# A change to a kernel

A Trainium2 kernel in raw Bass. Each change is traced through the code before it is run; then its result is given, and at the end why.

## The inputs

From the reference program:

~~~python
D_MODEL = 1024
BATCH = 1
SEQ = 256
DEPTH = 1
MEM_LEN = 256
ATT_HEADS = 8
ATT_HEAD_DIM = 64
ATT_WIDTH = ATT_HEADS * ATT_HEAD_DIM
MOBA_BLOCK = 256
MOBA_TOPK = 3
QUERY_CHUNK = 32
REL_BUCKETS = 32
REL_MAX_DIST = 128
CONV_WIDTH = D_MODEL // 2
CONV_K = 3
XATT_HEADS = 4
XATT_HEAD_DIM = 128
XATT_WIDTH = XATT_HEADS * XATT_HEAD_DIM
N_BRANCH = 3
N_EXPERTS = 32
TOP_K = 4
D_EXPERT = D_MODEL
SWIGLU_LIMIT = 7.0
SWIGLU_ALPHA = 1.702
ROUTE_BLOCK = 128
EPS = 1e-5
NEG = -1e30
IN_COLS = 3 * ATT_WIDTH + 3 * CONV_WIDTH + XATT_WIDTH + N_BRANCH * D_MODEL
kernel_name = "hybrid_moba_shortconv_xattn_moe"
_drawn_inputs = setup_inputs
def setup_inputs(seed: int = 0) -> dict:
    key = jax.random.key(seed)
    ks = jax.random.split(key, 24)
    f32 = jnp.float32
    L = DEPTH
    def nrm(k, shape, fan_in):
        return jax.random.normal(k, shape, f32) * (fan_in ** -0.5)
    def gain(k, shape):
        return 1.0 + 0.05 * jax.random.normal(k, shape, f32)
    return {
        "x": jax.random.normal(ks[0], (BATCH, SEQ, D_MODEL), f32),
        "mem": jax.random.normal(ks[1], (BATCH, MEM_LEN, D_MODEL), f32),
        "rel_bias": 0.3 * jax.random.normal(ks[2], (REL_BUCKETS, ATT_HEADS), f32),
        "norm_mix_g": gain(ks[3], (L, D_MODEL)),
        "w_in": nrm(ks[4], (L, D_MODEL, IN_COLS), D_MODEL),
        "b_gate": 0.1 * jax.random.normal(ks[5], (L, N_BRANCH, D_MODEL), f32),
        "conv_w": nrm(ks[6], (L, CONV_K, CONV_WIDTH), CONV_K),
        "norm_mem_g": gain(ks[7], (L, D_MODEL)),
        "w_mem_kv": nrm(ks[8], (L, D_MODEL, 2 * XATT_WIDTH), D_MODEL),
        "w_br_att": nrm(ks[9], (L, ATT_WIDTH, D_MODEL), ATT_WIDTH),
        "w_br_conv": nrm(ks[10], (L, CONV_WIDTH, D_MODEL), CONV_WIDTH),
        "w_br_xatt": nrm(ks[11], (L, XATT_WIDTH, D_MODEL), XATT_WIDTH),
        "w_out": nrm(ks[12], (L, D_MODEL, D_MODEL), D_MODEL),
        "norm_ffn_g": gain(ks[13], (L, D_MODEL)),
        "w_router": nrm(ks[14], (L, D_MODEL, N_EXPERTS), D_MODEL),
        "b_router": 0.01 * jax.random.normal(ks[15], (L, N_EXPERTS), f32),
        "w_gu": nrm(ks[16], (L, N_EXPERTS, D_MODEL, 2 * D_EXPERT), D_MODEL),
        "b_gu": 0.01 * jax.random.normal(ks[17], (L, N_EXPERTS, 2 * D_EXPERT), f32),
        "w_down": nrm(ks[18], (L, N_EXPERTS, D_EXPERT, D_MODEL), D_EXPERT),
        "b_down": 0.01 * jax.random.normal(ks[19], (L, N_EXPERTS, D_MODEL), f32),
        "norm_final_g": gain(ks[20], (D_MODEL,)),
    }
def setup_inputs(seed=0):
    import zlib
    import numpy as np
    out = dict(_drawn_inputs(seed))
    spreads = {}
    factors = {'norm_mem_g': 3.748, 'b_router': 3.136, 'b_gu': 8.0, 'b_down': 8.0}
    for name, (base, spread) in spreads.items():
        noise = np.random.default_rng([zlib.crc32(name.encode()), seed]).standard_normal(out[name].shape)
        drawn = base * np.exp(spread * noise) if base else spread * noise
        out[name] = __import__('jax').numpy.asarray(drawn.astype(out[name].dtype))
    for name, factor in factors.items():
        out[name] = (out[name] * factor).astype(out[name].dtype)
    return out
~~~

## The kernel

This version passes the check below. Parts that the changes do not touch are left out, as marked.

~~~python
import concourse.bass as bass
from concourse import mybir
import numpy as np
import math
from contextlib import ExitStack
P = 128
D = 1024
S = 256
M = 256
ATT_H, ATT_D = 8, 64
X_H, X_D = 4, 128
CONV = 512
E = 32
# ... lines 14 to 16 left out
EPS = 1e-5
# ... lines 18 to 21 left out
KC = D // P
TT = S // P
SLOTS = 64
PASSES = S // SLOTS
STEPS = PASSES * E
TOEP = 3 * P - 1
RING = 16
PIECE = 2048
# ... lines 30 to 34 left out
GROUPS = [(b, w, half) for b, w in BRANCHES for half in range(2)]
N_PROJ = len(PROJ)
FIRST_HEAD = N_PROJ - ATT_H
N_MIX = N_PROJ + 3 * len(GROUPS) + 4
# ... lines 39 to 41 left out
LAST_PIECE_SLOT = 12
def merged_tile(n):
    return GROUPS[n // 2][2] * 4 + (n % 2) * 2
def mixer_slot(p):
    return LAST_PIECE_SLOT if p == N_MIX - 1 else (p + 1 - (N_MIX - MIX_RING)) % MIX_RING
def mixer_loads(p):
    return sum(mixer_slot(q) == mixer_slot(p) for q in range(p + 1))
# ... lines 49 to 58 left out
    return DOWN_RUNS.get(e, ((0, 2), (2, 2)))
def up_landed(e, c):
# ... lines 61 to 66 stand in the diff
    c = np.zeros((P, C_KEPT), np.float32)
    r = np.arange(P)
    c[:, C_ID:C_ID + P] = np.eye(P)
    c[:, C_TRI:C_TRI + P] = np.triu(np.ones((P, P)), 1)
    c[:, C_SLOT:C_SLOT + P] = np.tile(np.arange(1, SLOTS + 1), 2)[None]
    c[:, C_HALF:C_HALF + P] = (r[:, None] % (2 * E) // E) == (r[None] // SLOTS)
# ... lines 73 to 89 left out
def build(nc, a, out, scratch, ctx):
# ... lines 91 to 97 left out
    def sb(name, shape, dt=fp32):
        return nc.alloc_sbuf_tensor(name, shape, dt)
# ... lines 100 to 106 left out
    ring = region("ring", [P, RING, PIECE])
    dring = region("dring", [P, DRING, PIECE])
    region_x = region("region_x", [P, 2048])
    region_h = region("region_h", [P, 2048])
    region_r = region("region_r", [P, 6152])
# ... lines 112 to 114 left out
    y_parts = sb("y_parts", [P, 1024], fp32r)
    consts = sb("consts", [P, C_KEPT])
    counting = sb("counting", [P, 2, P], mybir.dt.bfloat16)
    mask = nc.alloc_sbuf_tensor_at("mask", [P, TT, E], mybir.dt.bfloat16,
# ... lines 119 to 124 stand in the diff
    ident = consts[:, C_ID:C_ID + P]
    before = consts[:, C_TRI:C_TRI + P]
# ... lines 127 to 132 left out
    top, negtop, sums = stats[:, 0], stats[:, 1], stats[:, 2]
    w_high = [rounded(f"w_high{n}", [P, PIECE], "ring", (13 + n) * PIECE) for n in range(3)]
    w_low = [rounded(f"w_low{n}", [P, PIECE], "ring", n * PIECE) for n in range(LAST_PIECE_SLOT + 1)]
# ... lines 136 to 147 left out
    mem_nat = region_x[:, :].rearrange("p (t d) -> p t d", t=TT)
# ... lines 149 to 152 left out
    x2 = mem_nat
    x_nat = region_h[:, :].rearrange("p (t d) -> p t d", t=TT)
# ... lines 155 to 157 left out
    h2 = x_nat
# ... lines 159 to 162 left out
    bias = region_r[:, 0:2048].rearrange("p (h k) -> p h k", h=ATT_H)[:, :, ::-1]
# ... lines 164 to 168 left out
    vx = ring[:, 12, 1024:2048].rearrange("p (t c) -> p t c", t=TT)
    sig = [region_r[:, 5128 + 512 * n:5640 + 512 * n] for n in range(2)]
    rows = region_r[0:60, 5128:5256]
    table_hot = region_r[0:BUCKETS + 1, 5256:5264 + TOEP]
    table, hot = table_hot[:, 0:ATT_H], table_hot[:, ATT_H:]
# ... lines 174 to 180 stand in the diff
    hid = region_r[:, 1536:2048]
    hidT = region_r[:, 3072:3584]
# ... lines 183 to 191 left out
    wexp = region_r[:, 4356:4356 + 2 * (STEPS + 1)].rearrange("p (t s) -> p t s", t=TT)
    gat = region_r[:, 0:TT * 2 * SLOTS].rearrange("p (t s) -> p t s", t=TT)
    sca = region_r[:, 4740:4740 + TT * P].rearrange("p (t s) -> p t s", t=TT)
    w_slot = region_r[:, 6132:6133]
    g_fours = region_r[:, 6140:6148]
# ... lines 197 to 200 left out
    gain_out = ring[:, 8, 0:D]
    others = region_r[:, 3072:3136].rearrange("p (t e) -> p t e", t=TT)
# ... lines 203 to 209 stand in the diff
    def sem(name):
# ... lines 211 to 216 stand in the diff
    table_in, rows_in, bias_in, scratch_out = sem("table_in"), sem("rows_in"), sem("bias_in"), sem("scratch_out")
    x_again_in, b_gu_in, b_down_in, router_in = sem("x_again_in"), sem("b_gu_in"), sem("b_down_in"), sem("router_in")
    final_gain_in, out_done, g_fours_in = sem("final_gain_in"), sem("out_done"), sem("g_fours_in")
    piece_in = [sem(f"piece_in{n}") for n in range(RING)]
    down_in = [sem(f"down_in{n}") for n in range(DRING)]
    pieces_used, downs_used = sem("pieces_used"), sem("downs_used")
    cols_done, dist_done = sem("cols_done"), sem("dist_done")
    hT_done, scores_done = sem("hT_done"), sem("scores_done")
# ... lines 225 to 230 stand in the diff
    w_high_ready, w_low_ready = sem("w_high_ready"), sem("w_low_ready")
    gained, act_high, hT_parts = sem("gained"), sem("act_high"), sem("hT_parts")
    conv_high, conv_parts, y_att_high_ready = sem("conv_high"), sem("conv_parts"), sem("y_att_high_ready")
    merged_high_ready, merged_parts = sem("merged_high_ready"), sem("merged_parts")
    x_rstd_ready = sem("x_rstd_ready")
    cols_sb, dist_sb, mean_done, normed = sem("cols_sb"), sem("dist_sb"), sem("mean_done"), sem("normed")
# ... lines 237 to 240 left out
    best_ready, mask_sb, weights_sb, wexpT_sb = sem("best_ready"), sem("mask_sb"), sem("weights_sb"), sem("wexpT_sb")
    passes_ready = sem("passes_ready")
    gat_ready, sca_ready, sel_ready, xg_sb = sem("gat_ready"), sem("sca_ready"), sem("sel_ready"), sem("xg_sb")
# ... lines 244 to 250 stand in the diff
    y_att_sb, gates_sb, router_exp = sem("y_att_sb"), sem("gates_sb"), sem("router_exp")
# ... lines 252 to 254 left out
    def _(sp):
        def mixer_piece(p, src, chunks):
            if p >= MIX_RING:
                sp.wait_ge(pieces_used, p - MIX_RING + 1)
            q = mixer_slot(p)
            sp.dma_start(ring[:, q, :].rearrange("p (c n) -> p c n", c=chunks), src).then_inc(piece_in[q], 16)
# ... lines 261 to 266 left out
        first = ring[:, mixer_slot(0), :].rearrange("p (c n) -> p c n", c=KC)
# ... lines 268 to 280 left out
        for b, name, half in GROUPS:
# ... lines 282 to 305 left out
        def expert_down(expert, uses, runs):
            for j, n in runs:
                sp.wait_ge(downs_used, uses + j + n - 1)
                down_slots(expert, j, n)
        sp.wait_ge(pieces_used, N_PROJ + 12)
        down_slots(0, 2, 1)
        for c, n in up_runs(1):
            sp.wait_ge(pieces_used, N_MIX - MIX_RING + c + n - 1)
# ... lines 314 to 319 left out
        sp.wait_ge(pieces_used, N_MIX)
# ... lines 321 to 326 stand in the diff
        expert_down(1, 1, down_runs(1))
        expert_up(4, 8, N_MIX + 2 * KC + 1, up_runs(4))
        expert_down(2, 5, down_runs(2))
        expert_up(5, 0, N_MIX + 3 * KC + 1, up_runs(5))
# ... lines 331 to 338 left out
        def half_up(expert, h):
            sp.wait_ge(pieces_used, ups + expert * KC + 4 * h + 3)
# ... lines 341 to 348 left out
        for expert in range(E - 5, E - 2):
            half_up(expert, 0)
# ... lines 351 to 358 stand in the diff
        for j in range(DRING - 1):
            sp.wait_ge(downs_used, downs + (E - 1) * DRING + j)
            down_slots(E - 1, j, 1)
        sp.wait_ge(downs_used, downs + (E - 1) * DRING + (DRING - 1))
        last_rows = a["w_down"][0, E - 1, 512:1024, :].rearrange("(p k) n -> p k n", k=4)
# ... lines 364 to 374 stand in the diff
        pool.wait_ge(dist_sb, 1)
# ... lines 376 to 382 left out
        pool.dma_start(b_rt, a["b_router"].broadcast_to([P, E])).then_inc(router_in, 16)
        pool.dma_start(g_fours.rearrange("p (m k) -> p m k", k=4),
                       bass.AP(a["rows"].tensor, 16 * P, [[4, P], [512, 2], [1, 4]])).then_inc(g_fours_in, 16)
    @block.scalar
    def _(act):
        act.dma_start(rows, a["rows"]).then_inc(rows_in, 16)
        act.dma_start(table_hot, a["table_hot"]).then_inc(table_in, 16)
        act.wait_ge(mean_done, 1)
        act.activation(norm[:, 0, 4:6], norm[:, 0, 2:4], ACT.Sqrt)
# ... lines 392 to 399 stand in the diff
            q = mixer_slot(p)
            act.wait_ge(piece_in[q], 16 * mixer_loads(p))
            if p >= 3:
                act.wait_ge(pieces_used, p - 2)
            act.activation(w_high[p % 3][:, :], ring[:, q, :], ACT.Copy).then_inc(w_high_ready, 1)
        def act_high_part(u, src, dst):
            act.wait_ge(gained, u + 1)
            t, half = u % 4 // 2, u % 2
            cut = (slice(None), slice(4 * half, 4 * half + 4), slice(t * P, (t + 1) * P))
            act.activation(dst[cut], src[cut], ACT.Copy).then_inc(act_high, 1)
        def w_high_half_part(half, ready):
            cut = slice(half * 1024, half * 1024 + 1024)
            act.activation(w_high[0][:, cut], ring[:, mixer_slot(0), cut], ACT.Copy).then_inc(ready, 1)
# ... lines 413 to 416 left out
        act_high_part(2, memT, memT_high)
# ... lines 418 to 435 stand in the diff
            if hh < ATT_H:
                for n, cut in enumerate((slice(0, 256), slice(256, 384))):
                    last = act.activation(pr[:, cut], pr[:, cut], ACT.Exp, bias=negtop[:, hh, n:n + 1],
                                          accum_out=sums[:, hh, n:n + 1])
            else:
                act.wait_ge(probsT_done, hh - 1)
                for n in range(TT):
                    cut = slice(n * 256, n * 256 + 256)
                    last = act.activation(pr[:, cut], bank[2 + hh % 2][:, cut], ACT.Exp,
                                          bias=negtop[:, hh, n:n + 1], scale=X_D ** -0.5,
                                          accum_out=sums[:, hh, n:n + 1])
# ... lines 447 to 495 left out
        for g in range(len(GROUPS)):
# ... lines 497 to 501 left out
            w_high_part(p + 4)
            heads(ATT_H + 2 * g + 1)
            merged_high_part(2 * g)
            w_high_part(p + 5)
# ... lines 506 to 512 stand in the diff
        for u in range(2):
            act.wait_ge(x2T_done, u + 1)
            act.activation(x2T[:, 4 * u:4 * u + 4, 0:P], bank[6 + u][:, :].rearrange("p (c t) -> p c t", c=4), ACT.Copy)\
                .then_inc(x2T_copied, 1)
        act.wait_ge(x2_sb, 4)
        act.wait_ge(sq_done, TT + 1)
# ... lines 519 to 521 left out
        for m in range(2):
            cut = slice(m * 512, m * 512 + 512)
# ... lines 524 to 532 left out
        more = act.value_load(more_i32[0:1, 0:1], min_val=0, max_val=PASSES - 1)
# ... lines 534 to 539 left out
        def slots(s, ps):
            act.wait_ge(scaT_done, s + 1)
            act.wait_ge(y_ready, s + 1)
            act.activation(unused, ps[:, 0:TT * P], ACT.Copy, accum_out=w_slot).then_inc(w_slot_ready, 1)
        def weighted_high(s, ps):
            act.wait_ge(downs_used, (s + 1) * DRING)
            act.wait_ge(w_slot_ready, s + 1)
            act.activation(y_parts[0:64, 0:512], ps[0:64, :], ACT.Copy, scale=w_slot[0:64, :]).then_inc(y_high, 1)
            act.activation(y_parts[64:128, 512:1024], ps[64:128, :], ACT.Copy, scale=w_slot[64:128, :])\
                .then_inc(y_high, 1)
        def one_expert(s):
            hidden(s)
            slots(s, y_ps)
            sigmoid_of(s + 1)
            weighted_high(s, y_ps)
# ... lines 555 to 568 stand in the diff
        act.wait_ge(downs_used, (s + 2) * DRING)
        act.wait_ge(w_slot_ready, s + 2)
# ... lines 571 to 590 stand in the diff
        steps = [0]
        def link(ins):
# ... lines 593 to 606 stand in the diff
                ins.then_inc(h2_scale_ready, 1)
                dve.wait_ge(h2_scale_ready, 1)
            elif n == 1:
                ins.then_inc(x_rstd_ready, 1)
            else:
                link(ins)
        def with_gain(ps, gain, dst, half, t, done):
            g4 = gain[:, 4 * half:4 * half + 4].unsqueeze(2).broadcast_to([P, 4, P])
            dve.tensor_tensor(dst[:, 4 * half:4 * half + 4, t * P:(t + 1) * P],
                              ps[:, :].rearrange("p (c t) -> p c t", c=4), g4, ALU.mult).then_inc(done, 1)
        dve.wait_ge(cols_done, 1)
        dve.tensor_copy(cols[:, :], bank[2][:, 0:60]).then_inc(cols_sb, 1)
        def act_low_part(u, src, high, low):
            dve.wait_ge(act_high, u + 1)
            t, half = u % 4 // 2, u % 2
            cut = (slice(None), slice(4 * half, 4 * half + 4), slice(t * P, (t + 1) * P))
            dve.tensor_tensor(low[cut], src[cut], high[cut].bitcast(fp32), ALU.subtract).then_inc(hT_parts, 1)
        def w_low_part(p):
            if p >= N_MIX:
                return
            q = mixer_slot(p)
            dve.wait_ge(w_high_ready, p + 1)
            dve.tensor_tensor(w_low[q][:, :], ring[:, q, :], w_high[p % 3][:, :].bitcast(fp32), ALU.subtract)\
                .then_inc(w_low_ready, 1)
# ... lines 631 to 633 left out
        def w_low_half_part(half, high, low):
            cut = slice(half * 1024, half * 1024 + 1024)
            dve.wait_ge(high, 1)
            dve.tensor_tensor(w_low[mixer_slot(0)][:, cut], ring[:, mixer_slot(0), cut], w_high[0][:, cut].bitcast(fp32),
                              ALU.subtract).then_inc(low, 1)
# ... lines 639 to 645 left out
        first_gain(3)
# ... lines 647 to 658 stand in the diff
            ps = bank[u % 2][:, :].rearrange("p (k t) -> p k t", k=2)
            name, col = PROJ[u]
            if name == "w_mem_kv":
# ... lines 662 to 666 left out
                if j < 2:
                    ins = dve.tensor_tensor(kx[:, 2 * j:2 * j + 2, :], ps,
# ... lines 669 to 679 left out
            elif col >= CU:
                k = (col - CU) // P
                dve.wait_ge(proj_sb, u - 1)
                ins = dve.tensor_tensor(z[:, k:k + 2, 2:], ps, z[:, k:k + 2, 2:], ALU.mult)
# ... lines 684 to 686 left out
            else:
                k = (col - CB) // P
                ins = dve.tensor_tensor(y_conv[:, k:k + 2, :], ps, y_conv[:, k:k + 2, :], ALU.mult)
# ... lines 690 to 698 left out
        def head_top(hh):
            dve.wait_ge(scores_done, hh + 1)
            ps, pr = bank[2 + hh % 2], probs[hh % 2]
            if hh < ATT_H:
# ... lines 703 to 712 left out
                scale = 1.0
            else:
                link(dve.tensor_reduce(top[:, hh, :], ps[:, :].rearrange("p (t k) -> p t k", t=TT), AX.X, ALU.max))
                scale = X_D ** -0.5
# ... lines 717 to 725 left out
        def pv_low(hh):
# ... lines 727 to 729 left out
            high, low, k = (y_att_high, y_att_low, hh // 2) if hh < ATT_H else (y_x_high, y_x_low, hh - ATT_H)
# ... lines 731 to 738 left out
        def conv_low(k):
            dve.wait_ge(conv_high, k // 2 + 1)
            dve.tensor_tensor(y_conv_low[:, k:k + 2, :], y_conv[:, k:k + 2, :],
                              y_conv_high[:, k:k + 2, :].bitcast(fp32), ALU.subtract).then_inc(conv_parts, 1)
        projection(0)
        w_low_part(2)
        dve.wait_ge(ident_in, 16)
# ... lines 746 to 751 stand in the diff
            heads_before(p - FIRST_HEAD)
# ... lines 753 to 825 left out
        for t in range(TT):
            for half in range(2):
                if 2 * t + half < 3:
                    dve.wait_ge(mixed_done, 2 * t + half + 1)
                else:
                    dve.wait_ge(pieces_used, N_MIX)
                cut = slice(half * 512, half * 512 + 512)
                dve.tensor_tensor(x2[:, t, cut], bank[2 + 2 * t + half][:, :], x_again[:, t, cut], ALU.add).then_inc(x2_sb, 1)
# ... lines 834 to 836 left out
                .then_inc(x2T_sb, 1)
# ... lines 838 to 844 stand in the diff
                                            ALU.mult, ALU.add)
        link(last)
        dve.max(best[:, 0, :], logit[:, 0, :])
        link(dve.max(best[:, 1, :], logit[:, 1, :]))
        link(dve.memset(best[:, :, TOPK:], -3.4e38))
# ... lines 850 to 852 left out
        dve.tensor_scalar(small[:, 0:2], best[:, :, 0], -1.0, None, ALU.mult).then_inc(best_ready, 1)
# ... lines 854 to 863 left out
        def gathered_half(ps, n, half):
            dve.tensor_tensor(xg[n][:, 4 * half:4 * half + 4, :], ps[:, :].rearrange("p (c s) -> p c s", c=4),
                              g_fours[:, 4 * half:4 * half + 4].unsqueeze(2).broadcast_to([P, 4, 2 * SLOTS]), ALU.mult)\
                .then_inc(xg_sb, 1)
        def scatter_matrix(s):
            for t in range(TT):
# ... lines 870 to 896 stand in the diff
        link(dve.tensor_reduce(small[:, 2:4], elog, AX.X, ALU.add))
        link(dve.reciprocal(small[:, 4:6], small[:, 2:4]))
        for t in range(TT):
            dve.tensor_scalar(wexp[:, t, 0:STEPS].rearrange("p (b e) -> p b e", b=PASSES),
                              elog[:, t, :].unsqueeze(1).broadcast_to([P, PASSES, E]), small[:, 4 + t:5 + t], None, ALU.mult)
# ... lines 902 to 909 stand in the diff
            dve.wait_ge(pieces_used, (s + 1) * KC + N_MIX)
# ... lines 911 to 914 left out
            dve.scalar_tensor_tensor(hid, hid, 1.0, g_sb, ALU.add, ALU.mult).then_inc(hid_half, 1)
            dve.wait_ge(hid_half, s + 1)
            dve.wait_ge(sig_ready, s + 1)
            dve.tensor_tensor(hid_by_row, hid_fours, sg_fours, ALU.mult).then_inc(hid_ready, 1)
# ... lines 919 to 947 left out
        dve.wait_ge(gathered, 2)
# ... lines 949 to 951 left out
        more = dve.value_load(more_i32[0:1, 0:1], min_val=0, max_val=PASSES - 1)
        with dve.Fori(0, more * (E // 4) + (E // 4 - 1)) as i:
            expert_steps(i, False)
        expert_steps(more * (E // 4) + (E // 4 - 1), True)
        s = more * E + (E - 1)
        dve.wait_ge(w_slot_ready, s + 1)
        dve.tensor_scalar(last_scaT.rearrange("p t s -> p (t s)"), lin_ps[:, 0:TT * P], 0.0, None, ALU.not_equal)\
            .then_inc(scaT_sb, 1)
# ... lines 960 to 987 stand in the diff
                ins = mm(dst, lhsT[l][at_l], rhs[r][at_r], start=first and n == 0, stop=last and n == 2)
            return ins
        def transposed(src, u, out_bank, done):
            t, half = u // 2, u % 2
            for c in range(4):
                last = transpose(out_bank[:, c * P:(c + 1) * P], src[:, t, (4 * half + c) * P:(4 * half + c + 1) * P], ident)
# ... lines 994 to 1006 left out
        def first_projection():
            high, low = [w.rearrange("p (c n) -> p c n", c=KC) for w in (w_high[0][:, :], w_low[mixer_slot(0)][:, :])]
            for k in range(2):
                dst, cut = bank[0][:, k * 256:k * 256 + 256], slice(k * P, k * P + P)
                for half in range(2):
                    cs = range(4 * half, 4 * half + 4)
                    if k == 0:
                        pe.wait_ge((w_high_half, w_high_ready)[half], 1)
# ... lines 1015 to 1020 left out
                    if k == 0:
                        pe.wait_ge((w_low_half, w_low_ready)[half], 1)
                    for c in cs:
                        last = mm(dst, memT_high[:, c, cut], low[:, c, :], start=False, stop=(c == KC - 1))
            last.then_inc(pieces_used, 1)
# ... lines 1026 to 1032 stand in the diff
            for k in range(2):
# ... lines 1034 to 1039 stand in the diff
        def scores_of_two(u):
            if u:
# ... lines 1042 to 1047 left out
            for dst, q, k in two:
                mm(dst[:, 256:384], q[:, 0:P], k[:, 0:P], start=True, stop=True).then_inc(scores_done, 1)
# ... lines 1050 to 1206 left out
        mm(bank[7][:, 2 * E:3 * E], ones, mask[:, 1, :], start=False, stop=True).then_inc(rank_done, 1)
        start_sum(0, 1)
        def gather(ps, half):
            for c in range(4):
                for t in range(TT):
                    at = (4 * half + c) * P
# ... lines 1213 to 1234 stand in the diff
            bias_rows(0)
            bias_rows(1)
        def up(i, u, e, between, first=False):
# ... lines 1238 to 1245 stand in the diff
                    pe.wait_ge(piece_in[slot0 + c], i * 32 + 16 * (u // 2) + 16 * (loads_before(slot0 + c) + 1))
                elif e is not None and c in dict(up_runs(e)):
                    pe.wait_ge(piece_in[slot0 + c], 16 * (loads_before(slot0 + c) + up_landed(e, c)))
                for k, ps in enumerate((gate_ps, lin_ps)):
                    for half in range(2):
                        last = mm(ps[64 * half:64 * half + 64, :], xg[u // 2][:, c, 64 * (u % 2):64 * (u % 2) + 64],
                                  ring[:, slot0 + c, k * F + half * 512:k * F + half * 512 + 512],
                                  start=False, stop=(c == KC - 1))
                last.then_inc(pieces_used, 1)
                if c in between:
                    between[c]()
# ... lines 1257 to 1278 left out
        def down(s, e, ps=y_ps, between=None):
# ... lines 1280 to 1283 left out
            for c in range(KC):
# ... lines 1285 to 1289 left out
                for half in range(2):
                    at = (c % 2) * D + half * 512
# ... lines 1292 to 1299 left out
        def next_half(i, u):
            if u % 2 == 0:
# ... lines 1302 to 1308 stand in the diff
            hidden_transposed(0, 2)
            pe.wait_ge(y_ready, 1)
            slots_transposed(0, y_ps)
# ... lines 1312 to 1314 left out
        up(0, 1, 1, {2: first_small_products, 5: next_first_half})
        down(0, 0)
        begin(2)
        start_sum(1, 1)
# ... lines 1319 to 1325 stand in the diff
        def one_expert(i, u, e):
            s = i * 4 + u
            nxt = (i, u + 1) if u < 3 else (i + 1, 0)
            up(*nxt, None if e is None else e + 1, {2: lambda: small_products(i, u)})
# ... lines 1330 to 1334 left out
        more = pe.value_load(more_i32[0:1, 0:1], min_val=0, max_val=PASSES - 1)
        with pe.Fori(0, more * (E // 4) + (E // 4 - 2)) as i:
            for u in range(4):
                one_expert(i + 1, u, None)
        i = more * (E // 4) + (E // 4 - 1)
        for u in range(3):
# ... lines 1341 to 1351 stand in the diff
            if u < 1:
# ... lines 1353 to 1391 left out
~~~

## The check

Each version is built for the chip and then run in the instruction-level simulator with its race detector on. The run must end, and the outputs must be finite and agree with the reference within bounds. A version can fail by a data race, a semaphore race, a deadlock, NaN or inf, wrong values, a read of memory that it has not written, or a refusal by the build. The simulator fills memory that was never written with NaN and refuses most reads of bytes that still belong to an earlier tile. The race detector takes semaphore waits and drains, with what follows from them, as order. Queue order serves between TensorE's matmuls and transposes, except in the row-tile case below; on another engine it does not order a compute instruction's write after an earlier compute instruction's read, whatever the distance. It also counts as data races, when nothing orders them, two engines on one PSUM bank and 32-partition quadrant, reads included; two matmuls from different row tiles of one tiling mode into one bank and quadrant; and two Pool instructions in which different Q7 cores both read or both write the same 16 partitions, the cores being counted from each operand's start partition. A wait on an engine's compute instruction covers its earlier compute instructions. Most reads of SBUF or PSUM bytes last written under another tensor's name are refused, padding included.

## Change 1, to the kernel above

~~~diff
--- before.py
+++ after.py
@@ -61,6 +61,7 @@
     return sum((c in dict(up_runs(x))) for x in range(e % 2, e + 1, 2))
 def down_landed(e, j):
     return sum((j in dict(down_runs(x))) for x in range(e + 1))
+FIRST_GATHERS = ((0, 1, 6), (1, 1, 3), (2, 2, 6), (4, 2, 7), (6, 2, 6))
 C_ID, C_TRI, C_SLOT, C_HALF, C_PICK = 0, P, 2 * P, 3 * P, 4 * P
 C_KEPT = C_PICK + STEPS + 1
 def shape_constants():
@@ -119,6 +120,7 @@
                                    offset=at_of["region_r"] + 4 * 5384)
     cols = sb("cols", [P, 60])
     zero = sb("zero", [P, 2])
+    eps = sb("eps", [P, 1])
     stats = sb("stats", [P, 3, HEADS, 2])
     norm = sb("norm", [P, 4, 8])
     more_i32 = sb("more_i32", [1, 1], i32)
@@ -174,7 +176,7 @@
     bias_of_dist = region_r[0:ATT_H, 5650:5650 + TOEP]
     squares2 = region_r[:, 3072:4096].unsqueeze(1).broadcast_to([P, TT, D])
     b_gu = region_r[:, 4096:5120]
-    b_down = region_x[0:E, 0:D]
+    b_down = region_r[:, 3840:4096]
     xg = [region_x[:, 1024 * n:1024 * n + 1024].rearrange("p (c s) -> p c s", c=KC) for n in range(2)]
     g_sb = region_r[:, 512:1024]
     sg = region_r[:, 1024:1536]
@@ -203,7 +205,7 @@
     small = region_r[:, 5572:5588]
     w_rt = region_r[:, 5588:5844].rearrange("p (c e) -> p c e", c=KC)
     b_rt = region_r[:, 5844:5876]
-    wexpT = region_r[0:E, 5876:6132]
+    wexpT = region_r[:, 5876:6132]
     bank = [nc.alloc_psum_tensor(f"bank{n}", [P, 512], fp32) for n in range(8)]
     acc = [bank[0:2], bank[2:4]]
     gate_ps, lin_ps, tr_ps, y_ps = bank[4], bank[5], bank[6], bank[7]
@@ -211,6 +213,7 @@
         return ctx.enter_context(nc.semaphore(name))
     ident_in, consts_in = sem("ident_in"), sem("consts_in")
     first_half_in, w_high_half, w_low_half = sem("first_half_in"), sem("w_high_half"), sem("w_low_half")
+    second_high_half, second_low_half = sem("second_high_half"), sem("second_low_half")
     ones_ready, diag_ready, rstd_row_done, rstd_row_sb = sem("ones_ready"), sem("diag_ready"), sem("rstd_row_done"), sem("rstd_row_sb")
     x_in = [sem(f"x_in{t}") for t in range(TT)]
     mem_in = [sem(f"mem_in{t}") for t in range(TT)]
@@ -225,6 +228,7 @@
     probsT_done, pv_done, branch_done = sem("probsT_done"), sem("pv_done"), sem("branch_done")
     mixed_done = sem("mixed_done")
     x2T_done, logit_parts_done, logits_done, rank_done = sem("x2T_done"), sem("logit_parts_done"), sem("logits_done"), sem("rank_done")
+    first_biases = sem("first_biases")
     wexpT_done, acc_done = sem("wexpT_done"), sem("acc_done")
     gathered, scaT_done, hidT_done = sem("gathered"), sem("scaT_done"), sem("hidT_done")
     first_gathered, first_xg_sb = sem("first_gathered"), sem("first_xg_sb")
@@ -244,7 +248,7 @@
     g_ready, up_read, hid_half, hid_ready = sem("g_ready"), sem("up_read"), sem("hid_half"), sem("hid_ready")
     scaT_sb, y_ready = sem("scaT_sb"), sem("y_ready")
     fin_sb, gained_out, dve_step = sem("fin_sb"), sem("gained_out"), sem("dve_step")
-    last_half_squared = sem("last_half_squared")
+    half_squared, first_half_mean, final_root = sem("half_squared"), sem("first_half_mean"), sem("final_root")
     last_slot_in, y_first_half, scale_ready, scaled = sem("last_slot_in"), sem("y_first_half"), sem("scale_ready"), sem("scaled")
     x2T_copied = sem("x2T_copied")
     sq_done, root_done, exp_done, probsT_sb = sem("sq_done"), sem("root_done"), sem("exp_done"), sem("probsT_sb")
@@ -321,6 +325,8 @@
         up_chunks(0, 12, 4, 2)
         down_slots(0, 3, 1)
         sp.wait_ge(passes_ready, 1)
+        for q in range(4):
+            sp.dma_start(b_down[E * q:E * q + E, :], a["b_down"][0, :, 256 * q:256 * q + 256]).then_inc(b_down_in, 16)
         more = sp.value_load(more_i32[0:1, 0:1], min_val=0, max_val=PASSES - 1)
         expert_up(2, 8, N_MIX + 1, up_runs(2))
         expert_up(3, 0, N_MIX + KC + 1, up_runs(3))
@@ -351,8 +357,6 @@
             half_up(expert, 1)
             late_down(expert - 1)
         expert_up(E - 2, 8, ups + (E - 2) * KC, up_runs(E - 2))
-        sp.wait_ge(pieces_used, more * (KC * E) + (KC * (E - 2) + N_MIX))
-        sp.dma_start(b_down, a["b_down"][0]).then_inc(b_down_in, 16)
         late_down(E - 3)
         expert_up(E - 1, 0, ups + (E - 1) * KC, up_runs(E - 1))
         late_down(E - 2)
@@ -364,11 +368,10 @@
         for k, landed in ((2, down_in[DRING - 1]), (3, last_slot_in)):
             sp.dma_start(dring[:, DRING - 1, (k - 2) * D:(k - 1) * D], last_rows[:, k, :]).then_inc(landed, 16)
         sp.dma_start(gain_out, a["norm_final_g"].unsqueeze(0).broadcast_to([P, D])).then_inc(final_gain_in, 16)
-        for half in range(2):
+        for n, (t, half) in enumerate(((0, 0), (0, 1), (1, 0))):
             cut = slice(half * 512, half * 512 + 512)
-            for t in range(TT - half):
-                sp.wait_ge(scaled if t else fin_sb, half + 1)
-                sp.dma_start(out[0, t * P:(t + 1) * P, cut], x2[:, t, cut]).then_inc(out_done, 16)
+            sp.wait_ge(fin_sb, n + 1)
+            sp.dma_start(out[0, t * P:(t + 1) * P, cut], x2[:, t, cut]).then_inc(out_done, 16)
         sp.wait_ge(out_done, 16 * 2 * TT)
     @block.gpsimd
     def _(pool):
@@ -392,8 +395,11 @@
         def square_sums(src, into, n, t):
             act.activation(into[:, t, :], src[:, t, :], ACT.Square, accum_out=norm[:, n, t:t + 1]).then_inc(sq_done, 1)
         def root(n):
-            act.wait_ge(mean_done, n + 2)
-            act.activation(norm[:, n, 4:6], norm[:, n, 2:4], ACT.Sqrt).then_inc(root_done, 1)
+            if n:
+                act.wait_ge(sq_done, TT * n)
+            else:
+                act.wait_ge(mean_done, 2)
+            act.activation(norm[:, n, 4:6], norm[:, n, 0:2], ACT.Sqrt, bias=eps[:, 0:1], scale=1.0 / D).then_inc(root_done, 1)
         def w_high_part(p):
             if p >= N_MIX:
                 return
@@ -418,18 +424,17 @@
         act.wait_ge(piece_in[mixer_slot(0)], 16)
         w_high_half_part(1, w_high_ready)
         act_high_part(3, memT, memT_high)
-        w_high_part(1)
+        act.wait_ge(piece_in[mixer_slot(1)], 16 * mixer_loads(1))
+        for half, ready in enumerate((second_high_half, w_high_ready)):
+            cut = slice(half * 1024, half * 1024 + 1024)
+            act.activation(w_high[1][:, cut], ring[:, mixer_slot(1), cut], ACT.Copy).then_inc(ready, 1)
         w_high_part(2)
         root(0)
         for t in range(TT):
             act.wait_ge(x_in[t], 16)
             square_sums(x_nat, squares1, 1, t)
-        act.wait_ge(sq_done, TT)
+        root(1)
         w_high_part(3)
-        root(1)
-        act.wait_ge(x_rstd_ready, 1)
-        for t in range(TT):
-            act.activation(x_nat[:, t, :], x_nat[:, t, :], ACT.Copy, scale=norm[:, 1, 6 + t:7 + t]).then_inc(normed, 1)
         def exp(hh):
             act.wait_ge(top_ready, hh + 1)
             pr = probs[hh % 2]
@@ -506,7 +511,7 @@
             merged_high_part(2 * g + 1)
         w_high_part(N_MIX - 1)
         act.wait_ge(root_done, 2)
-        act.activation(norm[:, 2, 4:6], norm[:, 1, 2:4], ACT.Sqrt)
+        act.activation(norm[:, 2, 4:6], norm[:, 1, 4:6], ACT.Sqrt)
         act.wait_ge(x2_sb, 2)
         act.wait_ge(sq_done, TT)
         square_sums(x2, squares2, 2, 0)
@@ -555,14 +560,14 @@
         sigmoid_of(0)
         one_expert(0)
         act.wait_ge(wexpT_done, 1)
-        act.activation(wexpT, tr_ps[0:E, 0:TT * P], ACT.Copy).then_inc(wexpT_sb, 1)
+        act.activation(wexpT, tr_ps[:, 0:TT * P], ACT.Copy).then_inc(wexpT_sb, 1)
         with act.Fori(0, more * E + (E - 3)) as s:
             one_expert(s + 1)
         s = more * E + (E - 2)
         hidden(s)
         slots(s, y_ps)
         sigmoid_of(s + 1)
-        act.activation(norm[:, 3, 4:6], norm[:, 1, 2:4], ACT.Sqrt)
+        act.activation(norm[:, 1, 2:4], norm[:, 1, 4:6], ACT.Sqrt)
         hidden(s + 1)
         weighted_high(s, y_ps)
         slots(s + 1, lin_ps)
@@ -571,20 +576,18 @@
         act.activation(last_y[0:64, :], gate_ps[0:64, :], ACT.Copy, scale=w_slot[0:64, :]).then_inc(y_high, 1)
         for t in range(TT):
             act.wait_ge(acc_done, t + 1)
-            for half in ((0, 1), (1, 0))[t]:
-                if t and half == 0:
-                    last.then_inc(last_half_squared, 1)
+            for half in range(2):
+                if t and half:
                     act.wait_ge(gained_out, 1)
-                last = act.activation(h2[:, t, half * 512:half * 512 + 512], acc[t][half][:, :], ACT.Square,
-                                      accum_out=norm[:, 3, 2 * t + half:2 * t + half + 1])
-            last.then_inc(sq_done, 1)
-        act.wait_ge(mean_done, 5)
-        act.activation(norm[:, 3, 6:8], norm[:, 3, 4:6], ACT.Sqrt).then_inc(root_done, 1)
-        act.wait_ge(scale_ready, 1)
-        for half in range(2):
-            cut = slice(half * 512, half * 512 + 512)
-            act.activation(x2[:, 1, cut], x2[:, 1, cut], ACT.Copy, scale=norm[:, 3, 5:6]).then_inc(scaled, 1)
-        act.wait_ge(scaled, 2)
+                act.activation(h2[:, t, half * 512:half * 512 + 512], acc[t][half][:, :], ACT.Square,
+                               accum_out=norm[:, 3, 2 * t + half:2 * t + half + 1]).then_inc(half_squared, 1)
+            act.wait_ge(first_half_mean, t + 1)
+            act.wait_ge(half_squared, 2 * t + 2)
+            act.activation(norm[:, 3, 6 + t:7 + t], norm[:, 3, 2 * t + 1:2 * t + 2], ACT.Sqrt,
+                           bias=norm[:, 3, 4 + t:5 + t], scale=1.0 / D).then_inc(final_root, 1)
+        act.wait_ge(scale_ready, 2)
+        act.activation(x2[:, 1, 512:D], x2[:, 1, 512:D], ACT.Copy, scale=norm[:, 3, 5:6]).then_inc(scaled, 1)
+        act.wait_ge(scaled, 1)
         act.dma_start(out[0, P:2 * P, 512:D], x2[:, 1, 512:D]).then_inc(out_done, 16)
     @block.vector
     def _(dve):
@@ -593,14 +596,12 @@
             steps[0] += 1
             ins.then_inc(dve_step, 1)
             dve.wait_ge(dve_step, steps[0])
+        dve.memset(eps[:, :], EPS)
         dve.memset(norm[:, 0, 2:4], 1.0).then_inc(mean_done, 1)
         dve.memset(counting[:, 1, :], 1.0)
         dve.memset(all_ones, 1.0).then_inc(ones_ready, 1)
         dve.memset(z[:, :, 0:2], 0.0)
         def rstd(n):
-            if n:
-                dve.wait_ge(sq_done, TT * n)
-            dve.tensor_scalar(norm[:, n, 2:4], norm[:, n, 0:2], 1.0 / D, EPS, ALU.mult, ALU.add).then_inc(mean_done, 1)
             dve.wait_ge(root_done, n + 1)
             ins = dve.reciprocal(norm[:, n, 6:8], norm[:, n, 4:6])
             if n == 2:
@@ -647,12 +648,18 @@
         w_low_half_part(1, w_high_ready, w_low_ready)
         act_low_part(2, memT, memT_high, memT_low)
         act_low_part(3, memT, memT_high, memT_low)
+        for half, (high, low) in enumerate(((second_high_half, second_low_half), (w_high_ready, w_low_ready))):
+            cut = slice(half * 1024, half * 1024 + 1024)
+            dve.wait_ge(high, half + 1)
+            dve.tensor_tensor(w_low[mixer_slot(1)][:, cut], ring[:, mixer_slot(1), cut], w_high[1][:, cut].bitcast(fp32),
+                              ALU.subtract).then_inc(low, 1)
         for t in range(TT):
-            if t == 1:
-                w_low_part(1)
             dve.wait_ge(mem_in[t], 16)
-            link(dve.scalar_tensor_tensor(region_r[:, 0:1024], mem_nat[:, t, :], 1.0, mem_nat[:, t, :], ALU.mult, ALU.mult,
-                                          accum_out=norm[:, 0, t:t + 1]))
+            last = dve.scalar_tensor_tensor(region_r[:, 0:1024], mem_nat[:, t, :], 1.0, mem_nat[:, t, :], ALU.mult, ALU.mult,
+                                            accum_out=norm[:, 0, t:t + 1])
+            if t == 0:
+                link(last)
+        last.then_inc(mean_done, 1)
         rstd(0)
         def projection(u):
             dve.wait_ge(pieces_used, u + 1)
@@ -746,6 +753,9 @@
         for t in range(TT):
             dve.tensor_scalar(rstd_diag[:, t, :], ident, norm[:, 0, 6 + t:7 + t], None, ALU.mult).then_inc(diag_ready, 1)
         rstd(1)
+        dve.wait_ge(x_rstd_ready, 1)
+        for t in range(TT):
+            dve.tensor_scalar(x_nat[:, t, :], x_nat[:, t, :], norm[:, 1, 6 + t:7 + t], None, ALU.mult).then_inc(normed, 1)
         dve.wait_ge(dist_done, 1)
         dve.tensor_copy(bias_of_dist, bank[3][0:ATT_H, 0:TOEP]).then_inc(dist_sb, 1)
         for p in range(N_PROJ):
@@ -838,7 +848,8 @@
         for t in range(TT):
             dve.wait_ge(logit_parts_done, t + 1)
             dve.tensor_copy(logit_parts[:, t * P:(t + 1) * P], bank[6 + t][:, 0:P]).then_inc(logit_parts_sb, 1)
-        rstd(2)
+            if t == 0:
+                rstd(2)
         dve.wait_ge(logits_done, 1)
         for t in range(TT):
             last = dve.scalar_tensor_tensor(logit[:, t, :], bank[6][:, t * E:(t + 1) * E], norm[:, 2, 6 + t:7 + t], b_rt,
@@ -870,27 +881,28 @@
                 last = dve.tensor_scalar(sca[:, t, :], slot_no, place[:, t, bass.ds(s, 1)], wexp[:, t, bass.ds(s, 1)],
                                          ALU.is_equal, ALU.mult)
             last.then_inc(sca_ready, 1)
+        def first_chunks(n):
+            c, wide, ps = FIRST_GATHERS[n]
+            if n < 3:
+                dve.wait_ge(first_gathered, n + 1)
+            else:
+                dve.wait_ge(gathered, n - 2)
+            dve.tensor_tensor(xg[0][:, c:c + wide, :], bank[ps][:, 0:wide * P].rearrange("p (c s) -> p c s", c=wide),
+                              g_fours[:, c:c + wide].unsqueeze(2).broadcast_to([P, wide, 2 * SLOTS]), ALU.mult)\
+                .then_inc(first_xg_sb if n < 3 else xg_sb, 1)
         gather_matrices(0)
         link(dve.tensor_reduce(small[:, 6:7], bank[7][:, TT * E:(TT + 1) * E], AX.X, ALU.max))
         link(dve.tensor_scalar(small[:, 7:8], small[:, 6:7], float(SLOTS), None, ALU.is_gt))
+        dve.wait_ge(g_fours_in, 16)
+        first_chunks(0)
         for b in range(2, PASSES):
             link(dve.scalar_tensor_tensor(small[:, 6 + b:7 + b], small[:, 6:7], float(SLOTS * b),
                                           small[:, 5 + b:6 + b], ALU.is_gt, ALU.add))
+        first_chunks(1)
         dve.tensor_copy(more_i32[0:1, 0:1], small[0:1, 5 + PASSES:6 + PASSES]).then_inc(passes_ready, 1)
-        def first_quarter(n):
-            if n % 2:
-                dve.wait_ge(gathered, n // 2 + 1)
-            else:
-                dve.wait_ge(first_gathered, n // 2 + 1)
-            dve.tensor_tensor(xg[0][:, 2 * n:2 * n + 2, :],
-                              (tr_ps, y_ps)[n % 2][:, 0:2 * P].rearrange("p (c s) -> p c s", c=2),
-                              g_fours[:, 2 * n:2 * n + 2].unsqueeze(2).broadcast_to([P, 2, 2 * SLOTS]), ALU.mult)\
-                .then_inc(xg_sb if n % 2 else first_xg_sb, 1)
-        dve.wait_ge(g_fours_in, 16)
-        first_quarter(0)
         for b in range(1, PASSES):
             dve.tensor_scalar(place[:, :, b * E:(b + 1) * E], place[:, :, 0:E], float(-SLOTS * b), None, ALU.add)
-        first_quarter(1)
+        first_chunks(2)
         dve.wait_ge(router_exp, 1)
         dve.wait_ge(mask_sb, 1)
         link(dve.tensor_tensor(elog, elog, mask[:, :, :], ALU.mult))
@@ -902,8 +914,8 @@
         dve.memset(wexp[:, :, STEPS:], 0.0)
         last = dve.memset(place[:, :, STEPS:], -1.0)
         last.then_inc(weights_sb, 1)
-        first_quarter(2)
-        first_quarter(3)
+        first_chunks(3)
+        first_chunks(4)
         dve.wait_ge(weights_sb, 1)
         scatter_matrix(0)
         def activations(s):
@@ -960,28 +972,33 @@
         dve.wait_ge(downs_used, (s + 1) * DRING)
         dve.tensor_scalar(last_y[64:128, :], gate_ps[64:128, :], w_slot[64:128, :], None, ALU.mult).then_inc(y_ready, 1)
         dve.wait_ge(final_gain_in, 16)
+        def first_half_mean_of(t):
+            dve.wait_ge(half_squared, 2 * t + 1)
+            dve.tensor_scalar(norm[:, 3, 4 + t:5 + t], norm[:, 3, 2 * t:2 * t + 1], 1.0 / D, EPS, ALU.mult, ALU.add)\
+                .then_inc(first_half_mean, 1)
+        def scale_of(t):
+            dve.wait_ge(final_root, t + 1)
+            dve.reciprocal(norm[:, 3, 4 + t:5 + t], norm[:, 3, 6 + t:7 + t]).then_inc(scale_ready, 1)
+            dve.wait_ge(scale_ready, t + 1)
+        def final_half(t, half):
+            cut = slice(half * 512, half * 512 + 512)
+            dve.scalar_tensor_tensor(x2[:, t, cut], acc[t][half][:, :], norm[:, 3, 4 + t:5 + t], gain_out[:, cut],
+                                     ALU.mult, ALU.mult).then_inc(fin_sb, 1)
+        first_half_mean_of(0)
         dve.wait_ge(acc_done, 2)
-        for half in range(2):
-            cut = slice(half * 512, half * 512 + 512)
-            if half:
-                dve.wait_ge(last_half_squared, 1)
-            dve.tensor_tensor(x2[:, 1, cut], acc[1][half][:, :], gain_out[:, cut], ALU.mult).then_inc(gained_out, 1)
-        dve.wait_ge(sq_done, 3 * TT)
-        sums_of = norm[:, 3, 0:4].rearrange("p (t h) -> p h t", h=2)
-        link(dve.tensor_tensor(norm[:, 3, 4:6], sums_of[:, 0, :], sums_of[:, 1, :], ALU.add))
-        dve.tensor_scalar(norm[:, 3, 4:6], norm[:, 3, 4:6], 1.0 / D, EPS, ALU.mult, ALU.add).then_inc(mean_done, 1)
-        dve.wait_ge(root_done, 4)
-        dve.reciprocal(norm[:, 3, 4:6], norm[:, 3, 6:8]).then_inc(scale_ready, 1)
-        dve.wait_ge(scale_ready, 1)
-        for half in range(2):
-            cut = slice(half * 512, half * 512 + 512)
-            dve.scalar_tensor_tensor(x2[:, 0, cut], acc[0][half][:, :], norm[:, 3, 4:5], gain_out[:, cut],
-                                     ALU.mult, ALU.mult).then_inc(fin_sb, 1)
+        dve.tensor_tensor(x2[:, 1, 512:D], acc[1][1][:, :], gain_out[:, 512:D], ALU.mult).then_inc(gained_out, 1)
+        scale_of(0)
+        final_half(0, 0)
+        first_half_mean_of(1)
+        final_half(0, 1)
+        scale_of(1)
+        final_half(1, 0)
     @block.tensor
     def _(pe):
         mm, transpose = pe.matmul, pe.transpose
-        def parts(p, chunks):
-            pe.wait_ge(w_low_ready, p + 1)
+        def parts(p, chunks, whole=True):
+            if whole:
+                pe.wait_ge(w_low_ready, p + 1)
             return [w.rearrange("p (c n) -> p c n", c=chunks) for w in (w_high[p % 3][:, :], w_low[mixer_slot(p)][:, :])]
         def product(dst, lhsT, rhs, at_l, at_r, first, last):
             for n, (l, r) in enumerate(((0, 0), (0, 1), (1, 0))):
@@ -1026,7 +1043,9 @@
         def projection(u):
             if u >= 2:
                 pe.wait_ge(proj_sb, u - 1)
-            w = parts(u, KC)
+            if u == 1:
+                pe.wait_ge(second_low_half, 1)
+            w = parts(u, KC, u != 1)
             name, col = PROJ[u]
             src = (hT_high, hT_low) if name == "w_in" else (memT_high, memT_low)
             values = VA <= col < CB if name == "w_in" else col >= 512
@@ -1034,6 +1053,8 @@
                 dst, cut = bank[u % 2][:, k * 256:k * 256 + 256], slice(k * P, k * P + P)
                 for c in range(KC):
                     narrow, wide = (slice(None), c, cut), (slice(None), c, slice(0, 256))
+                    if u == 1 and k == 0 and c == 4:
+                        pe.wait_ge(w_low_ready, 2)
                     lhsT, rhs = (src, w) if values else (w, src)
                     last = product(dst, lhsT, rhs, narrow, wide, c == 0, c == KC - 1)
             last.then_inc(pieces_used, 1)
@@ -1213,22 +1234,21 @@
                     last = mm(ps[:, c * P:(c + 1) * P], h2[:, t, at:at + P], gat[:, t, :],
                               start=(t == 0), stop=(t == TT - 1))
             last.then_inc(gathered, 1)
-        def gather_quarter(n):
-            for c in range(2):
+        def gather_first(n):
+            first, wide, ps = FIRST_GATHERS[n]
+            for c in range(wide):
                 for t in range(TT):
-                    at = (2 * n + c) * P
-                    last = mm((tr_ps, y_ps)[n % 2][:, c * P:(c + 1) * P], h2[:, t, at:at + P], gat[:, t, :],
+                    at = (first + c) * P
+                    last = mm(bank[ps][:, c * P:(c + 1) * P], h2[:, t, at:at + P], gat[:, t, :],
                               start=(t == 0), stop=(t == TT - 1))
-            last.then_inc(gathered if n % 2 else first_gathered, 1)
-        def second_quarter():
+            last.then_inc(first_gathered if n < 3 else gathered, 1)
+        def gather_fourth():
             pe.wait_ge(passes_ready, 1)
-            gather_quarter(1)
-        def third_quarter():
             pe.wait_ge(h2_sb, 2 * TT)
-            gather_quarter(2)
+            gather_first(3)
         pe.wait_ge(h2_sb, TT)
         pe.wait_ge(gat_ready, 1)
-        gather_quarter(0)
+        gather_first(0)
         def begin(s):
             pe.wait_ge(up_read, s + 1)
             pe.wait_ge(sel_ready, s + 1)
@@ -1238,8 +1258,11 @@
             s = i * 4 + u
             slot0 = 8 if u % 2 == 0 else 0
             for c in range(KC):
-                if first and c % 2 == 0:
-                    pe.wait_ge(xg_sb if c % 4 else first_xg_sb, c // 4 + 1)
+                if first:
+                    if c in (0, 1, 2):
+                        pe.wait_ge(first_xg_sb, c + 1)
+                    if c in (4, 6):
+                        pe.wait_ge(xg_sb, c // 2 - 1)
                 elif u % 2 == 0 and c % 4 == 0:
                     pe.wait_ge(xg_sb, s + 1 + c // 4)
                 if c % 4 == 0:
@@ -1302,7 +1325,8 @@
                 pe.wait_ge(gat_ready, i * 2 + (u // 2 + 2))
             gather(tr_ps, u % 2)
         bias_rows(0)
-        up(0, 0, 0, {0: second_quarter, 2: third_quarter, 3: lambda: gather_quarter(3)}, True)
+        gather_first(1)
+        up(0, 0, 0, {0: lambda: gather_first(2), 2: gather_fourth, 3: lambda: gather_first(4)}, True)
         start_sum(1, 0)
         begin(1)
         def first_small_products():
@@ -1319,7 +1343,7 @@
         pe.wait_ge(weights_sb, 1)
         pe.wait_ge(xg_sb, 3)
         for t in range(TT):
-            last = transpose(tr_ps[0:E, t * P:(t + 1) * P], wexp[:, t, 0:E], ident)
+            last = transpose(tr_ps[:, t * P:(t + 1) * P], wexp[:, t, 0:STEPS], ident)
         last.then_inc(wexpT_done, 1)
         pe.wait_ge(wexpT_sb, 1)
         next_half(0, 1)
@@ -1341,11 +1365,16 @@
             s = i * 4 + u
             up(i, u + 1, E - 3 + u, {2: lambda: small_products(i, u, 3 - u // 2)})
             if u == 1:
-                pe.wait_ge(b_down_in, 16)
-                for t in range(TT):
-                    for half in range(2):
-                        mm(acc[t][half][:, :], wexpT[:, t * P:(t + 1) * P], b_down[:, half * 512:half * 512 + 512],
-                           start=False, stop=False)
+                pe.wait_ge(b_down_in, 64)
+                for turn in range(2):
+                    if turn:
+                        pe.wait_ge(first_biases, 4)
+                    for q in range(4):
+                        t, own = (q + turn) % 2, slice(E * q, E * q + E)
+                        last = mm(acc[t][q // 2][:, q % 2 * 256:q % 2 * 256 + 256], wexpT[own, t * P:(t + 1) * P],
+                                  b_down[own, :], start=False, stop=False)
+                        if turn == 0:
+                            last.then_inc(first_biases, 1)
             down(s, E - 4 + u)
             if u < 2:
                 begin(s + 2)
~~~

### Trace

1. Hunks, in order.
 - `FIRST_GATHERS`: first gather in chunks 1,1,2,2,2, banks 6,3,6,7,6.
 - `eps` [P,1].
 - `b_down` moves to `region_r[:, 3840:4096]`; `wexpT` is 128 rows.
 - New semaphores `second_high_half`, `second_low_half`, `first_biases`, `half_squared`, `first_half_mean`, `final_root`.
 - SP: four `b_down` loads after `passes_ready`; three outputs on `fin_sb`.
 - ACT: `root` takes raw sums with `bias=eps`; piece 1 rounded in halves; `x_nat` scaling leaves ACT; final squares and roots per token tile.
 - DVE: matching low halves, sums, scaling, `rstd(2)` earlier, `first_chunks`, new tail.
 - PE: projection 1 in halves, `gather_first`, 128-row transpose, bias product in four row tiles.

2. `eps`: who writes it first? `dve.memset(eps[:, :], EPS)` precedes the memset that raises `mean_done` to 1. ACT passes `mean_done` 1 early, and a wait covers the engine's earlier instructions. `root(0)` waits for `mean_done` 2, raised by the t=1 sum; t=0 was linked. Sqrt(sum/D + EPS) equals the old value. A [P,1] fp32 bias is a legal operand.

3. `root(1)` waits `sq_done` 2 and `root(2)` waits 4. The increments are two `squares1` and two `squares2`, so both match. The removed writes to `norm[:, n, 2:4]` had warm-up readers: these now read `norm[:, 1, 4:6]` after `root_done` 2, which is written. The later warm-up writes `norm[:, 1, 2:4]`, which no printed line reads afterwards.

4. Piece 1 halves. ACT raises `second_high_half` to 1, then `w_high_ready` from 1 to 2. DVE waits for `high` at `half + 1`: 1 and 2. It raises `second_low_half` to 1, then `w_low_ready` to 2. A half is 1024 columns, and 2048/8 = 256 per chunk, so it holds chunks 0 to 3. PE waits the first before c=0 and `w_low_ready` 2 at k=0, c=4; k=1 comes later. The high parts follow through DVE's wait.

5. Scaling of `x_nat` on DVE: could it overtake ACT's squares? `rstd(1)` waits `root_done` 2, behind both squares, which waited `x_in`. `x_rstd_ready` then orders the reciprocal before the pointer read. `normed` still gains two. Can it deadlock? ACT's `root(1)` now stands before `w_high_part(3)` and needs only its inputs and `root(0)`. DVE gives `mean_done` 2 before it waits `root_done` 1. No cycle.

6. `rstd(2)` runs after the t=0 logit copy. ACT's third root needs `x2_sb` and `x2T_done`, both before that point, and not the t=1 copy. DVE does not block what it awaits.

7. First gathers, by hand.
 - n=0: chunk 0 to bank 6, `first_gathered` 1, DVE raises `first_xg_sb` 1.
 - n=1: chunk 1 to bank 3, counts 2 and 2.
 - `up` at c=0 waits 1; `between[0]` runs n=2 into bank 6, after the n=0 read.
 - c=1 waits 2 and c=2 waits 3.
 - After c=2, n=3 into bank 7 waits `passes_ready` and `h2_sb` 4: `gathered` 1.
 - After c=3, n=4 into bank 6: `gathered` 2. The n=2 read was covered at c=2.
 - c=4 waits `xg_sb` 1, c=6 waits 2.
 Totals for `gathered` and `xg_sb` stay 2, so later counts keep their meaning.

8. Is bank 3 free at n=1? It was the mixer output for t=0, half 1, read by the DVE add that raised `x2_sb`; the router chain behind `gat_ready` follows it. As `acc[1][1]`, its `start_sum(1, 1)` comes after `up(0, 0, ...)`, where `first_xg_sb` 2 proves DVE's read done. Bank 7's rank counts are read by DVE before `passes_ready`, and n=3 waits for that.

9. `xg[0]` shares bytes with `x2[:, 0]`. Chunks 0 to 3 fill columns 0:512 and are written after a gather that waited `h2_sb` TT; chunks 4 to 7 follow `h2_sb` 2*TT. If `h2` is made half by half, as the `m` loop with its 512 cut suggests, the old values are consumed. The loop body is not printed.

10. New dependency: `passes_ready` now follows `first_chunks(1)`, which needs `bias_rows(0)` issued on PE. `gather_first(0)` needs `gat_ready` and `h2_sb`, both before DVE's chunk waits; `g_fours_in` is an early Pool load. PE's own `passes_ready` wait is after n=1 and n=2. No printed cycle; waits inside `bias_rows` are left out.

11. `b_down`: SP loads after `passes_ready`. The last printed writer of 3840:4096 is `squares2`; DVE's `root_done` 3 lies behind it. `hidT` ends at 3584. Definitions in lines 183 to 191 are not shown, so a tenant there cannot be excluded. Four loads give 64, and PE waits 64. Both printed views belong to `region_r`, so the tensor name does not change.

12. `wexpT`: the transpose takes `wexp[:, t, 0:STEPS]`, 128 columns, giving 128 rows. DVE filled all four passes with the same weights before `weights_sb`, so each 32-row block q holds the expert weights. `xg_sb` 3 frees bank 6 first; ACT copies all rows before `wexpT_sb` releases `next_half`.

13. Row tiles. Turn 0: q=0..3 to banks 0, 2, 1, 3. Turn 1: banks 2, 0, 3, 1. Within a turn no bank repeats; between turns PE waits `first_biases` 4. Each (t, quarter) pair is hit once with its columns `256*q`. Starts 0, 32, 64, 96 are the legal row tile positions the Trainium skill's tensor engine page names. Do neighbouring accumulations into these banks collide? The check counts different row tiles of one tiling mode; the passing 32-row product already stood among the same neighbours. Their exact shapes are left out, though `y_parts` halves match q//2.

14. Tail on ACT. Squares of banks 0, 1 raise `half_squared` 1, 2. After `first_half_mean` 1 the root uses bias `norm[3,4]` and input `norm[3,1]`. Then bank 2 gives 3; `gained_out` 1 gates bank 3, giving 4; the second root waits mean 2 and squared 4.

15. Tail on DVE. Mean 0 needs squared 1; bank 3 times gain raises `gained_out`; `final_root` 1 precedes the reciprocal over `norm[3,4]`, so ACT's bias read is finished. Banks 0 and 1 are read while ACT is on 2 or 3. Mean 1 awaits squared 3; `final_root` 2 precedes the bank 2 read. Does DVE meet ACT in bank 3? No: the skill's PSUM page says even two reads collide, and `act.wait_ge(gained_out, 1)` closes it. No cycle: DVE raises `first_half_mean` 1 and `gained_out` before it waits for `final_root` 1, and `first_half_mean` 2 before it waits for `final_root` 2.

16. Outputs. `fin_sb` 1, 2, 3 match (0,0), (0,1), (1,0). ACT scales (1,1) after `scale_ready` 2 and sends it after `scaled` 1. `out_done` totals 64, as SP awaits.

17. Weighing: all printed counts, banks and values close. The riskiest new access is the bias product over four row tiles, closed by `pe.wait_ge(first_biases, 4)` and the disjoint banks per turn. What remains is a hidden tenant of 3840:4096, which would be a race or wrong values, and hidden waits in `bias_rows`. The forecast is a pass.

Verdict before the run: it passes the check (chance of passing: 80 in 100).

### Result

The version passed the check. It also gave the right result on a Trainium2 chip.

## Why change 1 passed

A near version failed with a data race:

~~~text
PsumBankConflict: PSUM bank conflict (core 0): PE WRITE(bank0) and the earlier PE WRITE(bank0) both use PSUM bank 0, partitions 0-31, and nothing orders them: the earlier instruction is PE instruction #4074 and engine PE is only synchronized with PE instructions through #4031. PSUM collision: two Tensor Engine matmuls from different row tiles (stationary operands at SBUF partitions 0 and 32, tiling mode 32x128) write the same PSUM bank quadrant (partitions 0-127 and 0-127) without ordering. The PE array runs different row tiles of one tiling mode concurrently; on trn2 this is NRT error 1004 (PSUM_COLLISION) at 4 or more fp32 columns per matmul and silently wrong sums at 1-2 columns.
[cut]
~~~

From that version to this one:

~~~diff
--- before.py
+++ after.py
@@ -229,4 +229,5 @@
     mixed_done = sem("mixed_done")
     x2T_done, logit_parts_done, logits_done, rank_done = sem("x2T_done"), sem("logit_parts_done"), sem("logits_done"), sem("rank_done")
+    first_biases = sem("first_biases")
     wexpT_done, acc_done = sem("wexpT_done"), sem("acc_done")
     gathered, scaT_done, hidT_done = sem("gathered"), sem("scaT_done"), sem("hidT_done")
@@ -1366,9 +1367,13 @@
             if u == 1:
                 pe.wait_ge(b_down_in, 64)
-                for t in range(TT):
-                    for q in (0, 2, 1, 3):
-                        own = slice(E * q, E * q + E)
-                        mm(acc[t][q // 2][:, q % 2 * 256:q % 2 * 256 + 256], wexpT[own, t * P:(t + 1) * P], b_down[own, :],
-                           start=False, stop=False)
+                for turn in range(2):
+                    if turn:
+                        pe.wait_ge(first_biases, 4)
+                    for q in range(4):
+                        t, own = (q + turn) % 2, slice(E * q, E * q + E)
+                        last = mm(acc[t][q // 2][:, q % 2 * 256:q % 2 * 256 + 256], wexpT[own, t * P:(t + 1) * P],
+                                  b_down[own, :], start=False, stop=False)
+                        if turn == 0:
+                            last.then_inc(first_biases, 1)
             down(s, E - 4 + u)
             if u < 2:
~~~

The easiest place to break was the new bias product. It cuts the output columns into four quarters, each with its own 32-row stationary operand, `wexpT[own, ...]`, starting at partitions 0, 32, 64 and 96. Bank `acc[t][q // 2]` therefore receives two row tiles: q=0 and q=1, or q=2 and q=3.

In the near version, t=0 wrote banks 0, 1, 0, 1 in the order `(0, 2, 1, 3)`, with no wait. The message gives bank 0 and stationary starts 0 and 32: bank 0 is `acc[0][0]`, and of the products in these lines only q=0 and q=1 of t=0 write it, from those starts. Their columns, 0:256 and 256:512, are disjoint, but that does not help. By the message and the PSUM skill page, different row tiles of one tiling mode may not write one bank and quadrant at once, and software must order them.

This version alternates t. Turn 0 writes banks 0, 2, 1, 3 and turn 1 writes banks 2, 0, 3, 1, so no bank repeats inside a turn. All four turn-0 products carry `last.then_inc(first_biases, 1)`, and `pe.wait_ge(first_biases, 4)` holds turn 1 until they complete. The block runs once, outside the `Fori`, so the count of 4 is exact. Every (t, q) pair still occurs once. The chip run also gave the right result.

The trace in hindsight. The forecast was right. Step 13 decided it: it computed banks 0, 2, 1, 3 and then 2, 0, 3, 1, and named the wait for 4; both recount correctly. Step 9 (how `h2` is made), step 10 (`bias_rows`), step 11 (tenants of columns 3840:4096) and step 13 (shapes of the neighbouring accumulations) rested on left-out lines. The result settles these for the inputs run: no race, hang or wrong value was reported. Step 13's question about neighbours is answered by the pass in the simulator and the right result on the chip, not by any printed shape.

To carry over. When a product is split over row tiles, list the PSUM bank of each tile's output: two row tiles of one tiling mode that share a bank and quadrant need a completion wait or an explicit drain between them, even with disjoint columns.
